# A change to a kernel

A Trainium2 kernel in raw Bass. Each change is traced through the code before it is run; then its result is given, and at the end why.

## The inputs

From the reference program:

~~~python
D_MODEL = 1024
BATCH = 1
SEQ = 1024
DEPTH = 2
DEC_BATCH = 8
DEC_SEQ = 16
PAST_LEN = 2048
CHUNK = 64
HEAD_DIM = 64
ROPE_THETA = 10000.0
NORM_EPS = 1e-6
Q_BLOCK = 128
NEG_INF = -1e30
SCALE = HEAD_DIM ** -0.5
A_Q_HEADS = 8
A_KV_HEADS = 2
A_GROUP = A_Q_HEADS // A_KV_HEADS
WINDOW = 128
WINDOW_CHUNKS = WINDOW // CHUNK
B_HEADS = 4
C_HEADS = 16
FORGET_BIAS_CENTER = 4.0
D_FF = -(-(8 * D_MODEL) // (3 * 256)) * 256
N_EVEN = (DEPTH + 1) // 2
N_ODD = DEPTH // 2
A_Q_W = A_Q_HEADS * HEAD_DIM
A_KV_W = A_KV_HEADS * HEAD_DIM
B_QK_W = 2 * B_HEADS * HEAD_DIM
B_V_W = B_HEADS * 2 * HEAD_DIM
AB_IN = A_Q_W + 2 * A_KV_W + 2 * B_QK_W + B_V_W
AB_OUT = A_Q_W + B_V_W
AB_SPLITS = (A_Q_W, A_Q_W + A_KV_W, A_Q_W + 2 * A_KV_W, A_Q_W + 2 * A_KV_W + B_QK_W, A_Q_W + 2 * A_KV_W + 2 * B_QK_W)
C_W = C_HEADS * HEAD_DIM
C_IN = 3 * C_W + C_HEADS
kernel_name = 'hybrid_streaming_encoder_step'
_drawn_inputs = setup_inputs
def setup_inputs(seed: int = 0) -> dict:
    key = jax.random.key(seed)
    ks = jax.random.split(key, 20)
    def nrm(k, shape, scale=1.0):
        return jax.random.normal(k, shape, jnp.float32) * scale
    win = min(WINDOW, PAST_LEN)
    return {
        'x_prompt': nrm(ks[0], (BATCH, SEQ, D_MODEL)),
        'x_sample': nrm(ks[1], (DEC_BATCH, DEC_SEQ, D_MODEL)),
        'cache_a_k': nrm(ks[2], (N_EVEN, DEC_BATCH, win, A_KV_HEADS, HEAD_DIM)),
        'cache_a_v': nrm(ks[3], (N_EVEN, DEC_BATCH, win, A_KV_HEADS, HEAD_DIM)),
        'cache_b_k': nrm(ks[4], (N_EVEN, DEC_BATCH, PAST_LEN, 2 * B_HEADS, HEAD_DIM)),
        'cache_b_v': nrm(ks[5], (N_EVEN, DEC_BATCH, PAST_LEN, B_HEADS, 2 * HEAD_DIM)),
        'cache_c_k': nrm(ks[6], (N_ODD, DEC_BATCH, PAST_LEN, C_HEADS, HEAD_DIM)),
        'cache_c_v': nrm(ks[7], (N_ODD, DEC_BATCH, PAST_LEN, C_HEADS, HEAD_DIM)),
        'cache_c_logf': jax.nn.log_sigmoid(FORGET_BIAS_CENTER + nrm(ks[8], (N_ODD, DEC_BATCH, PAST_LEN, C_HEADS))),
        'norm_gains': 1.0 + nrm(ks[9], (DEPTH, 4, D_MODEL), 0.02),
        'w_ab_in': nrm(ks[10], (N_EVEN, D_MODEL, AB_IN), D_MODEL ** -0.5),
        'w_ab_out': nrm(ks[11], (N_EVEN, AB_OUT, D_MODEL), AB_OUT ** -0.5),
        'a_sinks': nrm(ks[12], (N_EVEN, A_Q_HEADS), 0.5),
        'b_lambda': nrm(ks[13], (N_EVEN, 4, HEAD_DIM), 0.1),
        'b_subln': 1.0 + nrm(ks[14], (N_EVEN, 2 * HEAD_DIM), 0.02),
        'w_c_in': nrm(ks[15], (N_ODD, D_MODEL, C_IN), D_MODEL ** -0.5),
        'c_forget_bias': FORGET_BIAS_CENTER + nrm(ks[16], (N_ODD, C_HEADS), 0.1),
        'w_c_out': nrm(ks[17], (N_ODD, C_W, D_MODEL), C_W ** -0.5),
        'w_ffn_in': nrm(ks[18], (DEPTH, D_MODEL, 2 * D_FF), D_MODEL ** -0.5),
        'w_ffn_out': nrm(ks[19], (DEPTH, D_FF, D_MODEL), D_FF ** -0.5),
    }
def setup_inputs(seed=0):
    import zlib
    import numpy as np
    out = dict(_drawn_inputs(seed))
    spreads = {}
    factors = {'a_sinks': 8.0, 'b_lambda': 3.737, 'b_subln': 2.94}
    for name, (base, spread) in spreads.items():
        noise = np.random.default_rng([zlib.crc32(name.encode()), seed]).standard_normal(out[name].shape)
        drawn = base * np.exp(spread * noise) if base else spread * noise
        out[name] = __import__('jax').numpy.asarray(drawn.astype(out[name].dtype))
    for name, factor in factors.items():
        out[name] = (out[name] * factor).astype(out[name].dtype)
    return out
~~~

## The kernel

This version passes the check below. Parts that the changes do not touch are left out, as marked.

~~~python
import math
from contextlib import ExitStack, contextmanager
import numpy as np
import concourse.bass as bass
from concourse import mybir
F32 = mybir.dt.float32
F32R = mybir.dt.float32r
BF16 = mybir.dt.bfloat16
ALU = mybir.AluOpType
ACT = mybir.ActivationFunctionType
AX = mybir.AxisListType
P = 128
# ... lines 13 to 15 left out
TILES_P = PROMPT // P
TILES = TILES_P + 1
TOKENS = TILES * P
STREAMS, FRAMES, PAST = 8, 16, 2048
# ... lines 20 to 33 left out
def rows(ap, count=P):
    return bass.AP(ap.tensor, ap.offset, [[0, count]] + [list(x) for x in ap.ap[1:]])
class Stage:
# ... lines 37 to 39 left out
        self.before = self.nc.snapshot_sems()
# ... lines 41 to 49 left out
    def sem(self, name):
        return self.nc.alloc_semaphore(f"{self.name}_{name}")
# ... lines 52 to 64 left out
AB_PIECES = ((KA, 256), (QA, 512), (QB, 512), (KB, 512), (VB, 512))
AB_TURNED = (P, 512, 512, 512, 0)
AB_ROWS = (D, 0, 512, D + P)
AB_KEYS = (KA, KB)
def project_ab(nc, name, x_tile, gain, w, tables, q_hi, q_lo, q_sample, v, k_rows_out, v_rows_out, direct):
# ... lines 70 to 78 left out
    with Stage(nc, name) as st:
# ... lines 80 to 82 left out
        ident, minus_half = st.sb("ident", [P, P]), st.sb("minus_half", [P, 1])
# ... lines 84 to 107 left out
        def value_stores(s):
# ... lines 109 to 111 left out
            src = z[:, s % 2, AB_TURNED[c]:AB_PIECES[c][1]]
# ... lines 113 to 214 left out
        def _(act):
# ... lines 216 to 236 left out
            def columns_high(s):
# ... lines 238 to 241 left out
                dst = cols_hi[:, r % 2, 0:blocks]
# ... lines 243 to 387 left out
        ident = st.sb("ident", [P, P])
# ... lines 389 to 673 left out
def prompt_attention(nc, name, trips, q_rows, k_rows, v_cols, o_cols, hi, lo, y, o, dv, window=False,
                     causal=False, sinks=None, b_lambda=None, ck=None):
    units = 2 * TILES_P
    diff = b_lambda is not None
    first = [max(0, t - 1) if window else 0 for t in range(TILES_P)]
    count = [t + 1 - first[t] for t in range(TILES_P)]
# ... lines 680 to 692 left out
    with Stage(nc, name) as st:
# ... lines 694 to 703 left out
        ident = st.sb("ident", [P, P])
# ... lines 705 to 709 left out
        turned = st.ps("turned", [P, 2, 4, P])
# ... lines 711 to 713 left out
        scores_done, top_done, neg_done, exp_done, turned_done, pv_done, inv_done, out_done = (
            st.sem(n) for n in ("scores_done", "top_done", "neg_done", "exp_done", "turned_done",
# ... lines 716 to 718 left out
        if sinks is not None:
            sink, neg_sink = st.sb("sink", [P, 2]), st.sb("neg_sink", [P, 2])
            sink_exp = st.sb("sink_exp", [P, 4])
            neg_sink_done, sink_exp_done, total_done = (
                st.sem(n) for n in ("neg_sink_done", "sink_exp_done", "total_done"))
        if diff:
            lam = st.sb("lam", [P, 4, DH])
            lam_sum, lam_exp, neg_lam = st.sb("lam_sum", [P, 2]), st.sb("lam_exp", [P, 2]), st.sb("neg_lam", [P, 1])
            lam_loaded, lam_done, lam_exp_done = (st.sem(n) for n in ("lam_loaded", "lam_done", "lam_exp_done"))
# ... lines 728 to 811 left out
        def _(pe):
            pe.nop().then_inc(pv_done, 4)
            pe.wait_ge(setup, 9)
            def score(i, j):
# ... lines 816 to 823 left out
                for a in range(0, width, 512):
                    b = min(a + 512, width)
                    query, key = slice(t * P, (t + 1) * P), slice(first[t] * P + a, first[t] * P + b)
# ... lines 827 to 862 left out
        def copy_group(eng, i, j, odd):
            e, r, t = place(j)
            for g, a, b in unit_groups[r]:
# ... lines 866 to 869 left out
                dst, src = probs_t[:, j % 4, a:b, :], turned[:, odd, 0:b - a, :]
                if odd:
                    eng.activation(dst, src, ACT.Copy).then_inc(copied[1], 1)
                else:
                    eng.tensor_copy(dst, src).then_inc(copied[0], 1)
# ... lines 875 to 906 left out
        def _(dve):
# ... lines 908 to 910 left out
            if diff:
                dve.wait_ge(lam_loaded, 16)
                for x in range(2):
                    dve.tensor_tensor_reduce(lam[:, 2 * x, :], lam[:, 2 * x, :], lam[:, 2 * x + 1, :], 1.0, 0.0,
                                             ALU.mult, ALU.add, lam_sum[:, x:x + 1]).then_inc(lam_done, 1)
                dve.wait_ge(lam_exp_done, 1)
                dve.tensor_scalar(neg_lam[:], lam_exp[:, 1:2], lam_exp[:, 0:1], -LAM_INIT, ALU.subtract,
                                  ALU.add).then_inc(lam_done, 1)
# ... lines 919 to 921 left out
            def maximum(i, j):
                e, r, t = place(j)
                n = units * i + j
                if sinks is not None and r == 0:
                    dve.wait_ge(loaded[e], 16 * n_loads * i + 16 * n_loads)
                    dve.tensor_scalar(neg_sink[:, e:e + 1], sink[:, e:e + 1], -1.0, None,
                                      ALU.mult).then_inc(neg_sink_done, 1)
# ... lines 929 to 940 left out
            def output(i, j):
# ... lines 942 to 944 left out
                per = 1
                if sinks is not None:
                    dve.wait_ge(sink_exp_done, 4 + n + 1)
                    dve.tensor_tensor(total_j, total_j, sink_exp[:, j % 4:j % 4 + 1], ALU.add).then_inc(total_done, 1)
# ... lines 949 to 954 left out
                dst, src = out[:, e, t, :], pv[:, j % 2, 0:dv]
                if diff and e == 1:
                    dve.tensor_scalar(src, src, inv_j, neg_lam[:], ALU.mult, ALU.mult).then_inc(lam_done, 1)
# ... lines 958 to 960 left out
                    dve.tensor_tensor(dst, src, out[:, 0, t, :], ALU.add).then_inc(out_done, 1)
                else:
                    if r == 0 and not diff:
                        dve.wait_ge(stored[e], 16 * i + 16)
                    dve.tensor_scalar(dst, src, inv_j, None, ALU.mult).then_inc(out_done, 1)
# ... lines 966 to 981 left out
def joint_attention(nc, name, groups, hi, lo, k_first, v, v_cols, dv, q_sample, q_first, k_cache, v_cache, k_new, v_new,
                    o, o_first, ck=None, neg_c=None, row_mask=None, selector=None, row_odd=None, b_lambda=None):
    diff = b_lambda is not None
    S = TILES_P
    U = STREAMS * groups
    assert U == (2 * B_H if diff else C_H)
    width, bank = 4 * P, 512
    parts, per = 4, PAST // 4 // P
# ... lines 990 to 993 left out
    PG = [(a, min(a + 4, tiles)) for a in range(0, tiles, 4)]
    bank_of = (0, 1, 0, 0, 0)
    steps = S * U
    ring = 2
    Q = 32
# ... lines 999 to 1012 left out
    seq, count, emptied = {}, {}, {"act": 0, "dve": 0}
    engine_of = {}
    def use(key, engine, ops=1):
        seq[key] = len(seq)
        emptied[engine] += ops
        count[key], engine_of[key] = emptied[engine], engine
    def use_prompt(n):
        if n < steps:
            for g in range(len(group_of_step[n % S])):
                use(("p", n, g), "act")
    use_prompt(0)
    for u in range(U + 1):
        for s in range(S):
# ... lines 1026 to 1033 stand in the diff
    with Stage(nc, name) as st:
        q_rows_lo = P if ck is None else DH + 2
        q_hi, k_both = st.sb("q_hi", [P, 2, PROMPT], F32R), st.sb("k_both", [P, 2, PROMPT], F32R)
# ... lines 1037 to 1040 left out
        out, o_turn = st.sb("out", [P, TILES_P, P]), st.sb("o_turn", [P, 2 * P])
        ident, ident_b, mask = st.sb("ident", [P, P]), st.sb("ident_b", [P, P], BF16), st.sb("mask", [P, P], BF16)
# ... lines 1043 to 1045 left out
        turned = st.ps("turned", [P, ring, bank])
        pv = st.ps("pv", [P, bank])
        s_ps = st.ps("s_ps", [P, 2, bank])
        o_ps = s_ps[:, 1, 0:P]
        o_back = pv[:, 2 * P:]
        kc, vc = st.sb("kc", [P, 2, parts * per + 1, width]), st.sb("vc", [P, parts, per, width])
        new, turned_new = st.sb("new", [2 * Q, width]), st.sb("turned_new", [2 * Q, width])
        vn, kn, ktn = new[0:FRAMES], new[Q:], turned_new[Q:]
        q_all, q_blocks = st.sb("q_all", [P, 16, P // 2]), st.sb("q_blocks", [P, 8, 2, 2 * FRAMES])
        s_scores = st.sb("s_scores", [P, keys])
        s_probs = s_scores
# ... lines 1057 to 1059 left out
        o_rows = st.sb("o_rows", [P, P])
        qk_loaded, v_loaded, stored = st.sems("qk_loaded", 2), st.sems("v_loaded", 2), st.sems("stored", 4)
        kc_loaded, vc_loaded = st.sems("kc_loaded", 2 * parts), st.sems("vc_loaded", parts)
        (setup, turn_done, act_emptied, dve_emptied, scores_done, neg_done, exp_done, pv_done, inv_done, o_copied, back_done, out_done, pt_done, pt_copied) = (
# ... lines 1064 to 1072 stand in the diff
            lam = st.sb("lam", [P, 4, DH])
            lam_sum, lam_exp = st.sb("lam_sum", [P, 2]), st.sb("lam_exp", [P, 2])
            neg_lam, odd, weight = st.sb("neg_lam", [P, 2]), st.sb("odd", [P, 1]), st.sb("weight", [P, 1])
            inv_lam = st.sb("inv_lam", [P, S])
            o_first_head = st.sb("o_first_head", [P, 4, FRAMES])
            lam_loaded, lam_done, lam_exp_done, inv_lam_done, o_half = (
                st.sem(n) for n in ("lam_loaded", "lam_done", "lam_exp_done", "inv_lam_done", "o_half"))
        else:
# ... lines 1081 to 1083 left out
            bias_loaded, later_loaded = st.sems("bias_loaded", 2), st.sem("later_loaded")
# ... lines 1085 to 1096 left out
        def _(sp):
# ... lines 1098 to 1119 left out
            def store(k):
# ... lines 1121 to 1123 left out
                both = slice(a, b + 1, b - a)
                sp.wait_ge(out_done, 2 * (k + 1))
                sp.dma_start(o[0:PROMPT, c:c + P].rearrange("(t p) d -> p t d", p=P)[:, both],
                             out[:, both]).then_inc(stored[j], 16)
            def load_keys(u):
                if u >= 2:
                    sp.wait_ge(s_done, 2 * (u - 1))
                for x in range(parts):
                    sp.dma_start(kc[:, u % 2, 1 + per * x:1 + per * (x + 1)],
                                 k_cache[stream_of(u), x * span:(x + 1) * span, columns_of(u)].rearrange(
                                     "(t p) c -> p t c", p=P)).then_inc(kc_loaded[u % 2 * parts + x], 16)
            def load_new_keys(u):
                if u >= 1:
                    sp.wait_ge(ktn_done, u)
                sp.dma_start(kn[0:FRAMES], k_new[frames_of(u), columns_of(u)]).then_inc(new_loaded, 16)
            def load_bias(u):
                if diff:
                    return
                if u >= 2:
                    sp.wait_ge(s_done, 2 * (u - 1))
                    sp.wait_ge(turn_done, seq[("sn", u - 2)] + 1)
                first = stream_of(u) * C_H + 8 * (u // STREAMS)
                for a in range(4):
                    sp.dma_start(bias[Q * a:Q * a + 8, u % 2, 0:bank],
                                 neg_c[first:first + 8, a * bank:(a + 1) * bank]).then_inc(bias_loaded[u % 2], 16)
                sp.dma_start(bias[Q:Q + 8, u % 2, bank:], neg_c[first:first + 8, PAST:]).then_inc(bias_loaded[u % 2], 16)
            def load_values(u):
                if u >= 1:
                    sp.wait_ge(s_pv_done, u)
                sp.dma_start(vn[:], v_new[frames_of(u), columns_of(u)]).then_inc(vnew_loaded, 16)
                for x in range(parts):
                    sp.dma_start(vc[:, x], v_cache[stream_of(u), x * span:(x + 1) * span, columns_of(u)].rearrange(
                        "(t p) c -> p t c", p=P)).then_inc(vc_loaded[x], 16)
            def load_q(g):
# ... lines 1158 to 1160 left out
                for a in range(4):
                    sp.dma_start(q_all[Q * a:Q * a + Q], q_sample[first:first + width, streams].rearrange(
                        "(j p) n -> p j n", p=Q)).then_inc(q_loaded, 16)
# ... lines 1164 to 1171 left out
            if not diff:
                sp.dma_start(later[:], row_mask).then_inc(later_loaded, 16)
                for a in range(4):
                    sp.dma_start(select[Q * a:Q * a + 8], selector[0:8]).then_inc(later_loaded, 16)
# ... lines 1176 to 1200 left out
            for j in range(4):
                sp.wait_ge(stored[j], 16 * (U // 2))
            sp.wait_ge(dve_emptied, count[("fin", 0)])
            sp.wait_ge(act_emptied, count[("fin", 1)])
            sp.dma_start(o[PROMPT:TOKENS, o_first:o_first + pairs * P], s_out[:]).then_inc(s_stored, 16)
            sp.wait_ge(s_stored, 16)
# ... lines 1207 to 1247 left out
        def _(pe):
            def ring_slot(key):
                r = seq[key]
                if r >= ring:
                    old = key_at[r - ring]
                    pe.wait_ge(emptied_sem[engine_of[old]], count[old])
                return turned[:, r % ring]
            def wait_emptied(wanted):
                for engine in ("act", "dve"):
                    most = max([count[key] for key in wanted if engine_of[key] == engine], default=0)
                    if most:
                        pe.wait_ge(emptied_sem[engine], most)
            def score(n):
# ... lines 1261 to 1269 left out
                dst, query = scores_of(n), slice(t * P, (t + 1) * P)
# ... lines 1271 to 1274 left out
                pe.matmul(dst[:, size - P:size], ident_b[:], mask[:], start=False, stop=True).then_inc(scores_done, 1)
            def turn(n):
# ... lines 1277 to 1279 left out
                for g, (a, b) in enumerate(group_of_step[n % S]):
# ... lines 1281 to 1283 left out
                    last.then_inc(turn_done, 1)
            def attend(k):
# ... lines 1286 to 1295 left out
                for x in range(tile_at(2 * k + 1) + 1):
                    part = 0 if diff else x % 2 * dv
                    e = 0 if x <= t else 1
                    last = pe.matmul(pv[part:part + dv, e * P:2 * P], vp[:, h // 2 % 2, x, first:first + dv],
                                     probs_t[:, k % 2, x, e:2, :].rearrange("p e q -> p (e q)"),
                                     start=(x < P // dv), stop=(x > tile_at(2 * k + 1) - P // dv), skip_group_check=True)
                last.then_inc(pv_done, 1)
            def turn_back(k):
# ... lines 1304 to 1306 left out
                for e in range(2):
                    src = o_turn[:, e * P:(e + 1) * P]
                    if diff:
                        last = pe.transpose(o_back[:, e * P:(e + 1) * P], src, ident[:])
                    else:
# ... lines 1312 to 1326 stand in the diff
                                moving = kc[rows_a, u % 2, 0:parts * per, Q * hb:Q * hb + Q]
# ... lines 1328 to 1337 stand in the diff
                    if not diff:
                        pe.wait_ge(later_loaded, 80)
                pe.wait_ge(ktn_done, u + 1)
                pe.wait_ge(q_done, 2 * (u + 1))
                if not diff:
                    pe.wait_ge(bias_loaded[u % 2], 80 * (u // 2 + 1))
                slot = ring_slot(("sn", u))
                for step in range(4 if diff else 5):
                    for c in range(4):
                        hb = 4 * c + step
                        if step < 4:
                            weights, moving = q_blocks[Q:2 * Q, hb // 2, hb % 2], ktn[:, Q * hb:Q * hb + FRAMES]
                        else:
                            weights, moving = select[Q:2 * Q, Q * c:Q * c + Q], bias[Q:2 * Q, u % 2, bank:]
                        last = pe.matmul(slot[Q * c:Q * c + Q, 0:FRAMES], weights, moving, start=(step == 0),
                                         stop=(diff and step == 3), skip_group_check=True, tile_position=(Q, Q * c))
                if not diff:
                    last = pe.matmul(slot[:, 0:FRAMES], ident[:], later[:], start=False, stop=True, skip_group_check=True)
                last.then_inc(turn_done, 1)
# ... lines 1357 to 1363 stand in the diff
                    m = P if t < tiles - 1 else FRAMES
                    c = (t - a) * P
                    last = pe.transpose(s_ps[0:m, bank_of[gi], c:c + P], s_probs[:, t * P:t * P + m], ident[:])
                last.then_inc(pt_done, 1)
# ... lines 1368 to 1374 stand in the diff
                    new = t == tiles - 1
                    m = FRAMES if new else P
                    if new:
                        pe.wait_ge(pt_copied, len(PG) * (u + 1))
                    elif t % per == 0:
                        pe.wait_ge(vc_loaded[t // per], 16 * (u + 1))
                    for j in range(4):
                        values = vn[:, j * P:(j + 1) * P] if new else vc[:, t // per, t % per, j * P:(j + 1) * P]
                        last = pe.matmul(o_ps[32 * j:32 * j + 32, :], s_probs_t[0:m, t, 32 * j:32 * j + 32], values,
                                         start=(t == 0), stop=new, skip_group_check=True)
                if part == 1:
# ... lines 1386 to 1392 stand in the diff
            score(2)
            turn(0)
            for u in range(U + 1):
                for s in range(S):
# ... lines 1397 to 1399 left out
                    if u < U and s == 5:
                        score_new(u)
                    if 1 <= u <= U:
                        for gi in probs_at[s]:
                            turn_probs(u - 1, gi)
                    if n % 2 == 1:
                        attend((n - 1) // 2)
# ... lines 1407 to 1424 stand in the diff
        def copy_turned(eng, key, dst, src):
            eng.wait_ge(turn_done, seq[key] + 1)
            if engine_of[key] == "act":
                eng.activation(dst, src, ACT.Copy).then_inc(act_emptied, 1)
            else:
                eng.tensor_copy(dst, src).then_inc(dve_emptied, 1)
        def copy_prompt(eng, n):
# ... lines 1432 to 1434 left out
            for g, (a, b) in enumerate(group_of_step[n % S]):
                key = ("p", n, g)
# ... lines 1437 to 1440 left out
        def copy_probs(act, u, gi):
            a, b = PG[gi]
            m = P if b < tiles else FRAMES
            act.wait_ge(pt_done, len(PG) * u + gi + 1)
            if u:
                act.wait_ge(s_pv_done, u)
            act.activation(s_probs_t[0:m, a:b, :], s_ps[0:m, bank_of[gi], 0:(b - a) * P].rearrange("p (t q) -> p t q", q=P),
                           ACT.Copy).then_inc(pt_copied, 1)
        @block.scalar
        def _(act):
            def exponential(n):
# ... lines 1452 to 1454 left out
                if n >= 2:
                    act.wait_ge(turn_done, last_use(n - 2) + 1)
# ... lines 1457 to 1461 left out
            def copy_output(k):
                if not 0 <= k < pairs_p:
                    return
                act.wait_ge(pv_done, k + 1)
# ... lines 1466 to 1478 stand in the diff
                copy_turned(act, ("sn", u), s_scores[:, PAST:], turned[:, seq[("sn", u)] % ring, 0:FRAMES])
            def exponential_sample(u, half):
                act.wait_ge(s_neg_done, u + 1)
                if u:
                    act.wait_ge(s_inv_done, u)
                part = slice(0, PAST // 2) if half == 0 else slice(PAST // 2, keys)
                act.activation(s_probs[:, part], s_scores[:, part], ACT.Exp, bias=s_neg[:, 3:4],
# ... lines 1486 to 1490 left out
            exponential(1)
            copy_prompt(act, 0)
# ... lines 1493 to 1510 stand in the diff
                        for gi in probs_at[s]:
                            copy_probs(act, u - 1, gi)
# ... lines 1513 to 1516 left out
                    if u < U and s == 5:
                        copy_new_scores(u)
            copy_turned(act, ("fin", 1), s_out[:, pairs * P // 2:], turned[:, seq[("fin", 1)] % ring, 0:pairs * P // 2])
        @block.vector
        def _(dve):
# ... lines 1522 to 1528 left out
            def invert(n):
# ... lines 1530 to 1535 left out
                if diff and h % 2 == 1:
                    dve.wait_ge(inv_done, n + 1)
                    dve.tensor_scalar(inv_lam[:, n % S:n % S + 1], inv_n, neg_lam[:, 0:1], None,
                                      ALU.mult).then_inc(inv_lam_done, 1)
            def output(k):
# ... lines 1541 to 1550 left out
                for e in range(2):
                    n = 2 * k + e
                    src = o_back[:, e * dv:(e + 1) * dv]
                    if second:
                        dst = out[:, tile_at(n)]
                        dve.scalar_tensor_tensor(out=dst, in0=src, scalar=inv_lam[:, n % S:n % S + 1], in1=dst,
                                                 op0=ALU.mult, op1=ALU.add).then_inc(out_done, 1)
                    else:
                        first = 0 if diff else h % 2 * dv
                        dve.tensor_scalar(out[:, tile_at(n), first:first + dv], src, inv[:, n % S:n % S + 1], None,
                                          ALU.mult).then_inc(out_done, 1)
            def blocks(u):
                if u % 4 == 0:
                    dve.wait_ge(q_loaded, 64 * (u // 4 + 1))
                if u:
                    dve.wait_ge(s_done, 2 * u)
                frames = slice(u % 4 * FRAMES, (u % 4 + 1) * FRAMES)
                for hd in range(2):
                    dve.tensor_copy(q_blocks[:].rearrange("p (c e) b n -> p c e b n", e=2)[:, :, hd, :, FRAMES * hd:FRAMES * (hd + 1)],
                                    q_all[:, :, frames].rearrange("p (c e b) n -> p c e b n", e=2, b=2)[:, :, hd],
                                    ).then_inc(q_done, 1)
            def turn_keys(u, t):
                if u < U:
                    dve.wait_ge(kc_loaded[u % 2 * parts + t // per], 16 * (u // 2 + 1))
                    if u or t:
                        dve.wait_ge(kt_done, parts * per * u + t)
                    dve.transpose(kc[:, u % 2, t, :], kc[:, u % 2, t + 1, :]).then_inc(kt_done, 1)
            def turn_new(u):
                dve.wait_ge(new_loaded, 16 * (u + 1))
                if u:
# ... lines 1581 to 1591 stand in the diff
                if x == 1:
                    dve.wait_ge(s_max_done, 3 * u + 3)
                    dve.tensor_reduce(s_neg[:, 3:4], s_neg[:, 0:3], AX.X, ALU.min).then_inc(s_neg_done, 1)
            def inverse_sample(u):
                dve.wait_ge(s_exp_done, 2 * (u + 1))
                dve.tensor_tensor(s_total[:, 0:1], s_total[:, 0:1], s_total[:, 1:2], ALU.add).then_inc(s_total_done, 1)
                dve.wait_ge(s_total_done, u + 1)
                dve.reciprocal(s_inv[:, u % 2:u % 2 + 1], s_total[:, 0:1]).then_inc(s_inv_done, 1)
            def scale_output(u):
# ... lines 1601 to 1626 stand in the diff
                    dve.tensor_tensor_reduce(lam[:, 2 * x, :], lam[:, 2 * x, :], lam[:, 2 * x + 1, :], 1.0, 0.0,
                                             ALU.mult, ALU.add, lam_sum[:, x:x + 1]).then_inc(lam_done, 1)
            def weights_lambda():
                dve.wait_ge(lam_exp_done, 1)
                for x in range(2):
                    dve.tensor_scalar(neg_lam[:, x:x + 1], lam_exp[:, 1:2], lam_exp[:, 0:1], -LAM_INIT - x, ALU.subtract,
                                      ALU.add).then_inc(lam_done, 1)
                dve.wait_ge(lam_done, 4)
                dve.tensor_scalar(weight[:], odd[:], neg_lam[:, 1:2], 1.0, ALU.mult, ALU.add).then_inc(lam_done, 1)
# ... lines 1636 to 1639 left out
            for u in range(U + 1):
                for s in range(S):
                    n = S * u + s
                    if n % 2 == 1:
                        output((n - 3) // 2)
# ... lines 1645 to 1650 stand in the diff
                    if u < U and s == 3:
                        turn_new(u)
                    if u < U and s == 4:
# ... lines 1654 to 1656 left out
                    if 1 <= u <= U and s == 1:
                        maximum_sample(u - 1, 0)
                        maximum_sample(u - 1, 1)
                    if 1 <= u <= U and s == 4:
                        inverse_sample(u - 1)
                    if diff and u == 0 and s == 6:
                        products_lambda()
                    if diff and u == 1 and s == 0:
                        weights_lambda()
# ... lines 1666 to 1673 stand in the diff
    trios = [(0, 3), (3, 6), (6, STREAMS)]
    fours = [(0, 4), (4, STREAMS)]
    with Stage(nc, name) as st:
        kc, vc = st.sb("kc", [P, STREAMS, P]), st.sb("vc", [P, STREAMS, P])
        kn, vn = st.sb("kn", [FRAMES, STREAMS, P]), st.sb("vn", [FRAMES, STREAMS, P])
        kt = st.sb("kt", [P, STREAMS, keys])
        q_all = st.sb("q_all", [P, A_GROUP, P])
        q_blocks = st.sb("q_blocks", [P, STREAMS, P])
        probs = st.sb("probs", [P, STREAMS, keys])
        probs_t, probs_tn = st.sb("probs_t", [P, STREAMS, P]), st.sb("probs_tn", [FRAMES, STREAMS, P])
# ... lines 1684 to 1687 left out
        ident = st.sb("ident", [P, P])
        k_ps, s_ps, p_ps = st.ps("k_ps", [P, 3, 512]), st.ps("s_ps", [P, 3, 512]), st.ps("p_ps", [P, 2, 512])
        pn_ps, o_ps, back = k_ps, s_ps, s_ps[:, 2]
        (setup, k_loaded, v_loaded, q_loaded, sink_loaded, sink_done, q_done, k_turned, kt_done, s_done, top_done,
         neg_done, sink_top_done, exp_done, sink_exp_done, total_done, inv_done, norm_done, p_turned, pt_done, pv_done,
         o_done, o_turned, out_done, stored) = (st.sem(n) for n in (
# ... lines 1694 to 1721 left out
        def _(pe):
            pe.wait_ge(setup, 3)
            pe.wait_ge(k_loaded, 32)
            for a, b in trios:
                for x in range(a, b):
                    turned = keys_of(k_ps, x)
# ... lines 1728 to 1731 left out
            for g, (a, b) in enumerate(trios):
                pe.wait_ge(kt_done, g + 1)
                for x in range(a, b):
                    last = pe.matmul(keys_of(s_ps, x), q_blocks[:, x], kt[:, x], start=True, stop=True)
                last.then_inc(s_done, 1)
# ... lines 1737 to 1744 left out
            for h, (a, b) in enumerate(fours):
                pe.wait_ge(pt_done, 2 * (h + 1))
                pe.wait_ge(exp_done, STREAMS)
# ... lines 1748 to 1757 left out
        def _(act):
# ... lines 1759 to 1765 left out
            for h, (a, b) in enumerate(fours):
                act.wait_ge(p_turned, h + 1)
                act.activation(probs_t[:, a:b], p_ps[:, h].rearrange("p (b q) -> p b q", q=P), ACT.Copy).then_inc(pt_done, 1)
                act.activation(probs_tn[:, a:b], pn_ps[0:FRAMES, h].rearrange("p (b q) -> p b q", q=P),
                               ACT.Copy).then_inc(pt_done, 1)
        @block.vector
        def _(dve):
            dve.wait_ge(setup, 3)
            dve.wait_ge(q_loaded, 32)
            for kv in range(A_KV):
                part = slice(DH * kv, DH * kv + DH)
                dve.tensor_scalar(q_blocks[part, :, DH * kv:DH * kv + DH].rearrange("p b (g f) -> p b g f", f=FRAMES),
                                  q_all[part].rearrange("p g (b f) -> p b g f", f=FRAMES), 1.0, None,
                                  ALU.mult).then_inc(q_done, 1)
            for g, (a, b) in enumerate(trios):
                dve.wait_ge(k_turned, g + 1)
                dve.tensor_copy(kt[:, a:b], trio(k_ps, g)).then_inc(kt_done, 1)
            dve.wait_ge(sink_loaded, 16 * A_Q)
            dve.tensor_scalar(neg_sink[:], sink[:], -1.0, None, ALU.mult).then_inc(sink_done, 1)
            dve.wait_ge(sink_done, 1)
            for g, (a, b) in enumerate(trios):
                dve.wait_ge(s_done, g + 1)
                dve.tensor_reduce(top[:, a:b], trio(s_ps, g), AX.X, ALU.max, negate=True).then_inc(top_done, 1)
# ... lines 1789 to 1791 left out
                dve.tensor_scalar(sink_top[:, a:b], neg_top[:, a:b], sink[:], None, ALU.add).then_inc(sink_top_done, 1)
            for g, (a, b) in enumerate(trios):
                dve.wait_ge(sink_exp_done, g + 1)
                dve.wait_ge(exp_done, b)
                dve.tensor_tensor(total[:, a:b], total[:, a:b], sink_exp[:, a:b], ALU.add).then_inc(total_done, 1)
# ... lines 1797 to 1799 left out
                for x in range(a, b):
                    dve.tensor_scalar(probs[:, x], probs[:, x], inv[:, x:x + 1], None, ALU.mult).then_inc(norm_done, 1)
            for h, (a, b) in enumerate(fours):
                dve.wait_ge(pv_done, h + 1)
                for kv in range(A_KV):
                    part = slice(DH * kv, DH * kv + DH)
                    dve.tensor_scalar(out_t[part, :, a * FRAMES:b * FRAMES].rearrange("p g (b f) -> p b g f", f=FRAMES),
                                      o_ps[part, h].rearrange("p (b a g f) -> p b a g f", b=b - a, a=A_KV, f=FRAMES)[:, :, kv],
                                      1.0, None, ALU.mult).then_inc(o_done, 1)
# ... lines 1809 to 1811 left out
def merge(nc, name, o, w, gain, x_in, x_out, gain_next, ht_hi, ht_lo, load_next, subnorm=None):
    with Stage(nc, name) as st:
# ... lines 1814 to 1819 left out
        ident, minus_half = st.sb("ident", [P, P]), st.sb("minus_half", [P, B_H])
        total, inv, total_x, inv_x = (st.sb(n, [P, TILES]) for n in ("total", "inv", "total_x", "inv_x"))
        turned, turned_h = st.ps("turned", [P, 2, KT // 2, P]), st.ps("turned_h", [P, 2, KT // 2, P])
# ... lines 1823 to 1825 left out
        (setup, g_loaded, whi_done, wlo_done, turned_done, hi_done, lo_done, mm_done, total_done,
         inv_done, z_done, sum_done, total_x_done, inv_x_done, h_done, h_turned, hhi_done, hlo_done) = (
             st.sem(n) for n in (
# ... lines 1829 to 1831 left out
        if subnorm is not None:
# ... lines 1833 to 1835 left out
            sub_total_done, sub_inv_done, sub_done = (st.sem(n) for n in ("sub_total_done", "sub_inv_done", "sub_done"))
# ... lines 1837 to 1872 left out
        def _(pool):
# ... lines 1874 to 1887 left out
            def add(t):
                pool.wait_ge(x_loaded[t % 2], 16 * (t // 2 + 1))
                pool.wait_ge(z_done, t + 1)
                pool.tensor_tensor(z[:, t % 2], z[:, t % 2], x[:, t % 2], ALU.add).then_inc(sum_done, 1)
# ... lines 1892 to 2069 left out
def feed_forward(nc, name, x_in, ht_hi, ht_lo, first_raw, first_loaded, w_in, w_out, gain, x_out, gain_next=None):
# ... lines 2071 to 2073 left out
    with Stage(nc, name) as st:
# ... lines 2075 to 2097 left out
        turned = gate[:, 0:2].rearrange("p a (k n) -> p a k n", n=P)
        ident, minus_half = st.sb("ident", [P, P]), st.sb("minus_half", [P, 1])
# ... lines 2100 to 2136 left out
        def _(act):
# ... lines 2138 to 2152 left out
            def pair(i, more):
# ... lines 2154 to 2194 left out
        def _(dve):
# ... lines 2196 to 2214 left out
            def pair(i, more):
# ... lines 2216 to 2225 left out
            def add(i, t):
# ... lines 2227 to 2469 left out
~~~

## The check

Each version is built for the chip and then run in the instruction-level simulator with its race detector on. The run must end, and the outputs must be finite and agree with the reference within bounds. A version can fail by a data race, a semaphore race, a deadlock, NaN or inf, wrong values, a read of memory that it has not written, or a refusal by the build. The simulator fills memory that was never written with NaN and refuses most reads of bytes that still belong to an earlier tile. The race detector takes semaphore waits and drains, with what follows from them, as order. Queue order serves between TensorE's matmuls and transposes, except in the row-tile case below; on another engine it does not order a compute instruction's write after an earlier compute instruction's read, whatever the distance. It also counts as data races, when nothing orders them, two engines on one PSUM bank and 32-partition quadrant, reads included; two matmuls from different row tiles of one tiling mode into one bank and quadrant; and two Pool instructions in which different Q7 cores both read or both write the same 16 partitions, the cores being counted from each operand's start partition. A wait on an engine's compute instruction covers its earlier compute instructions. Most reads of SBUF or PSUM bytes last written under another tensor's name are refused, padding included.

## Change 1, to the kernel above

~~~diff
--- before.py
+++ after.py
@@ -1026,8 +1026,9 @@
             use_prompt(S * u + s + 1)
             if u < U and s == 5:
                 use(("sn", u), "act")
-            if 1 <= u <= U and s == 7:
-                use(("ot", u - 1), "dve", 1 if diff else 2)
+            if u < U and s == 7:
+                use(("sk", u, 0), "act")
+                use(("sk", u, 1), "act")
     use(("fin", 0), "dve")
     use(("fin", 1), "act")
     key_at = {r: key for key, r in seq.items()}
@@ -1064,9 +1065,10 @@
             st.sem(n) for n in ("setup", "turn_done", "act_emptied", "dve_emptied", "scores_done", "neg_done",
                                 "exp_done", "pv_done", "inv_done", "o_copied", "back_done", "out_done", "pt_done", "pt_copied"))
         (q_loaded, new_loaded, vnew_loaded, q_done, kt_done, ktn_done, s_done, s_copied, s_max_done, s_neg_done, s_exp_done, s_total_done, s_inv_done, s_pv_done,
-         scaled, s_stored) = (st.sem(n) for n in (
+         scaled, ot_done, ot_copied, s_stored) = (st.sem(n) for n in (
              "q_loaded", "new_loaded", "vnew_loaded", "q_done", "kt_done", "ktn_done", "s_done", "s_copied", "s_max_done", "s_neg_done", "s_exp_done", "s_total_done",
-             "s_inv_done", "s_pv_done", "scaled", "s_stored"))
+             "s_inv_done", "s_pv_done", "scaled", "ot_done", "ot_copied", "s_stored"))
+        out_ops = 1 if diff else 2
         emptied_sem = {"act": act_emptied, "dve": dve_emptied}
         n_qk_loads = 6 if ck is None else 7
         if diff:
@@ -1312,15 +1314,16 @@
                         held = DH if tile_at(2 * k + e) == 0 else P
                         last = pe.matmul(o_back[:, e * DH:(e + 1) * DH], src[0:held], halves[0:held], start=True, stop=True)
                 last.then_inc(back_done, 1)
-            def score_keys(u, pair):
-                if pair == 0:
-                    pe.wait_ge(kt_done, parts * per * (u + 1))
-                    if u:
-                        pe.wait_ge(scaled, u)
-                pe.wait_ge(s_copied, 4 * u + 2 * pair)
-                for step in range(4 if diff else 5):
+            def score_keys(u):
+                pe.wait_ge(kt_done, parts * per * (u + 1))
+                if u:
+                    pe.wait_ge(scaled, u)
+                    pe.wait_ge(ot_copied, out_ops * u)
+                banks = [ring_slot(("sk", u, 0)), ring_slot(("sk", u, 1)), s_ps[:, 0], s_ps[:, 1]]
+                n_steps = 4 if diff else 5
+                for step in range(n_steps):
                     for c in range(4):
-                        for a in (2 * pair, 2 * pair + 1):
+                        for a in range(4):
                             rows_a, hb = slice(Q * a, Q * a + Q), 4 * c + step
                             if step < 4:
                                 weights = q_blocks[rows_a, hb // 2, hb % 2]
@@ -1328,10 +1331,11 @@
                             else:
                                 weights = select[rows_a, Q * c:Q * c + Q]
                                 moving = bias[rows_a, u % 2, 0:bank].rearrange("p (t r) -> p t r", r=Q)
-                            last = pe.matmul(s_ps[Q * c:Q * c + Q, a % 2].rearrange("p (t r) -> p t r", r=Q), weights, moving,
-                                             start=(step == 0), stop=(step == (3 if diff else 4)), skip_group_check=True,
+                            last = pe.matmul(banks[a][Q * c:Q * c + Q].rearrange("p (t r) -> p t r", r=Q), weights, moving,
+                                             start=(step == 0), stop=(step == n_steps - 1), skip_group_check=True,
                                              tile_position=(Q * a, Q * c))
-                last.then_inc(s_done, 1)
+                            if step == n_steps - 1 and c == 3:
+                                last.then_inc(turn_done if a < 2 else s_done, 1)
             def score_new(u):
                 if u == 0:
                     pe.wait_ge(setup, 14)
@@ -1357,7 +1361,7 @@
             def turn_probs(u, gi):
                 a, b = PG[gi]
                 pe.wait_ge(s_exp_done, 2 * u + (1 if b <= per * 2 else 2))
-                pe.wait_ge(s_copied, 4 * (u + 1))
+                pe.wait_ge(s_copied, 2 * (u + 1))
                 if gi >= 2:
                     pe.wait_ge(pt_copied, len(PG) * u + (1, 3, 4)[gi - 2])
                 for t in range(a, b):
@@ -1368,7 +1372,7 @@
             def attend_sample(u, part):
                 pe.wait_ge(pt_copied, len(PG) * u + (2, 4)[part])
                 if part == 0:
-                    pe.wait_ge(s_copied, 4 * (u + 1))
+                    pe.wait_ge(s_copied, 2 * (u + 1))
                 else:
                     pe.wait_ge(vnew_loaded, 16 * (u + 1))
                 for t in ((range(0, 2 * per), range(2 * per, tiles))[part]):
@@ -1386,7 +1390,8 @@
                     last.then_inc(s_pv_done, 1)
             def turn_output(u):
                 pe.wait_ge(scaled, u + 1)
-                pe.transpose(ring_slot(("ot", u))[:, 0:P], o_rows[:], ident[:]).then_inc(turn_done, 1)
+                pe.wait_ge(pt_copied, len(PG) * (u + 1))
+                pe.transpose(s_ps[:, 0, 0:P], o_rows[:], ident[:]).then_inc(ot_done, 1)
             pe.wait_ge(setup, 10)
             score(0)
             score(1)
@@ -1407,18 +1412,18 @@
                     if 1 <= u <= U and s == 5:
                         turn_probs(u - 1, 4)
                         attend_sample(u - 1, 1)
-                    if u < U and s >= 6:
-                        score_keys(u, s - 6)
+                    if u < U and s == 7:
+                        score_keys(u)
                     if n % 2 == 0:
                         turn_back((n - 2) // 2)
                     if 1 <= u <= U and s == 4:
                         attend_sample(u - 1, 0)
                         turn_probs(u - 1, 2)
-                    if 1 <= u <= U and s == 7:
+                    if 1 <= u <= U and s == 6:
                         turn_output(u - 1)
             for part in range(2):
                 slot = ring_slot(("fin", part))
-                wait_emptied([("ot", U - 1)])
+                pe.wait_ge(ot_copied, out_ops * U)
                 for j in range(pairs // 2):
                     last = pe.transpose(slot[:, j * P:(j + 1) * P], out_t[:, part * pairs // 2 + j, :], ident[:])
                 last.then_inc(turn_done, 1)
@@ -1466,13 +1471,17 @@
                 if k >= 1:
                     act.wait_ge(back_done, k)
                 act.activation(o_turn[:], pv[:, 0:2 * P], ACT.Copy).then_inc(o_copied, 1)
-            def copy_scores(u, pair):
-                act.wait_ge(s_done, 2 * u + pair + 1)
+            def copy_scores(u, a):
+                if a < 2:
+                    act.wait_ge(turn_done, seq[("sk", u, a)] + 1)
+                else:
+                    act.wait_ge(s_done, 2 * (u + 1))
                 if u:
                     act.wait_ge(pt_done, len(PG) * u)
-                for a in (2 * pair, 2 * pair + 1):
-                    act.activation(s_scores[:, 0:PAST].rearrange("p (t a r) -> p a t r", a=4, r=Q)[:, a],
-                                   s_ps[:, a % 2].rearrange("p (t r) -> p t r", r=Q), ACT.Copy).then_inc(s_copied, 1)
+                dst = s_scores[:, 0:PAST].rearrange("p (t a r) -> p a t r", a=4, r=Q)[:, a]
+                src = turned[:, seq[("sk", u, a)] % ring] if a < 2 else s_ps[:, a - 2]
+                act.activation(dst, src.rearrange("p (t r) -> p t r", r=Q), ACT.Copy).then_inc(
+                    act_emptied if a < 2 else s_copied, 1)
             def copy_new_scores(u):
                 if u:
                     act.wait_ge(pt_done, len(PG) * u)
@@ -1493,18 +1502,20 @@
             for u in range(U + 1):
                 for s in range(S):
                     n = S * u + s
-                    if u < U and s == 7:
-                        copy_scores(u, 0)
                     exponential(n + 2)
                     if n % 2 == 0:
                         copy_output((n - 2) // 2)
                     if u >= 1 and s == 3:
                         exponential_sample(u - 1, 1)
+                    if u >= 1 and s == 0:
+                        copy_scores(u - 1, 0)
+                        copy_scores(u - 1, 1)
                     copy_prompt(act, n + 1)
                     if diff and u == 0 and s == 7:
                         exponential_lambda()
                     if u >= 1 and s == 0:
-                        copy_scores(u - 1, 1)
+                        copy_scores(u - 1, 2)
+                        copy_scores(u - 1, 3)
                     if u >= 1 and s == 2:
                         exponential_sample(u - 1, 0)
                     if u >= 1:
@@ -1581,11 +1592,13 @@
                     dve.wait_ge(turn_done, seq[("sn", u - 1)] + 1)
                 dve.transpose(ktn, kn).then_inc(ktn_done, 1)
             def maximum_sample(u, x):
-                dve.wait_ge(s_copied, 4 * u + 2 * x + 2)
+                if x == 0:
+                    dve.wait_ge(act_emptied, count[("sk", u, 1)])
+                else:
+                    dve.wait_ge(s_copied, 2 * (u + 1))
                 if u and x == 0:
                     dve.wait_ge(s_exp_done, 2 * u)
                 if x == 0:
-                    dve.wait_ge(act_emptied, count[("sn", u)])
                     dve.tensor_reduce(s_neg[:, 2:3], s_scores[:, PAST:], AX.X, ALU.max, negate=True).then_inc(s_max_done, 1)
                 part = s_scores[:, 0:PAST].rearrange("p (t x n) -> p x t n", x=2, n=2 * Q)[:, x]
                 dve.tensor_reduce(s_neg[:, x:x + 1], part, AX.XY, ALU.max, negate=True).then_inc(s_max_done, 1)
@@ -1601,26 +1614,26 @@
                 dve.wait_ge(s_pv_done, u + 1)
                 dve.wait_ge(s_inv_done, u + 1)
                 if u:
-                    dve.wait_ge(turn_done, seq[("ot", u - 1)] + 1)
+                    dve.wait_ge(ot_done, u)
                 if diff:
                     dve.tensor_scalar(o_rows[:], o_ps, s_inv[:, u % 2:u % 2 + 1], weight[:], ALU.mult,
                                       ALU.mult).then_inc(scaled, 1)
                 else:
                     dve.tensor_scalar(o_rows[:], o_ps, s_inv[:, u % 2:u % 2 + 1], None, ALU.mult).then_inc(scaled, 1)
             def copy_out(u):
-                key, g = ("ot", u), u // STREAMS
-                o_turn = turned[:, seq[key] % ring, 0:P].rearrange("p (j e f) -> p j e f", j=4, e=2)
-                dve.wait_ge(turn_done, seq[key] + 1)
+                g = u // STREAMS
+                o_turn = s_ps[:, 0, 0:P].rearrange("p (j e f) -> p j e f", j=4, e=2)
+                dve.wait_ge(ot_done, u + 1)
                 if diff:
                     dve.tensor_copy(o_first_head[:], o_turn[:, :, 0, :]).then_inc(o_half, 1)
                     dve.wait_ge(o_half, u + 1)
                     dve.tensor_tensor(out_t[:, 4 * g:4 * g + 4, frames_of(u)], o_first_head[:], o_turn[:, :, 1, :],
-                                      ALU.add).then_inc(dve_emptied, 1)
+                                      ALU.add).then_inc(ot_copied, 1)
                 else:
                     for hd in range(2):
                         part = slice(DH * hd, DH * hd + DH)
                         dve.tensor_scalar(out_t[part, 4 * g:4 * g + 4, frames_of(u)], o_turn[part, :, hd, :], 1.0, None,
-                                          ALU.mult).then_inc(dve_emptied, 1)
+                                          ALU.mult).then_inc(ot_copied, 1)
             def products_lambda():
                 dve.wait_ge(lam_loaded, 32)
                 for x in range(2):
@@ -1645,6 +1658,8 @@
                     if 1 <= u <= U and s == 6:
                         scale_output(u - 1)
                     maximum(n + 3)
+                    if 1 <= u <= U and s == 7:
+                        copy_out(u - 1)
                     turns = turns_at(u, s)
                     for v, t in turns[:len(turns) // 2]:
                         turn_keys(v, t)
@@ -1666,8 +1681,6 @@
                     invert(n)
                     for v, t in turns[len(turns) // 2:]:
                         turn_keys(v, t)
-                    if 1 <= u <= U and s == 7:
-                        copy_out(u - 1)
             copy_turned(dve, ("fin", 0), s_out[:, 0:pairs * P // 2], turned[:, seq[("fin", 0)] % ring, 0:pairs * P // 2])
 def sample_window(nc, name, q_sample, k_cache, v_cache, k_new, v_new, sinks, o):
     keys = WIN + FRAMES
~~~

### Trace

1. Hunks in order.
- `use` table: `("ot", u-1)` on dve goes; `("sk", u, 0)` and `("sk", u, 1)` on act come at `s == 7`.
- Semaphores `ot_done`, `ot_copied`; `out_ops` is 1 or 2.
- `score_keys(u)`: one call over four banks, two ring slots plus `s_ps[:, 0]`, `s_ps[:, 1]`; increments split between `turn_done` and `s_done`.
- `turn_probs`, `attend_sample`: wait `s_copied` at `2 * (u + 1)`.
- `turn_output`: writes `s_ps[:, 0, 0:P]`, at `s == 6`; `score_keys` only at `s == 7`; "fin" waits `ot_copied`.
- ACT `copy_scores(u, a)`: a = 0, 1 from the ring, 2, 3 from `s_ps`; all at `s == 0` of the next trip.
- DVE `maximum_sample` waits; `scale_output` waits `ot_done`; `copy_out` reads `s_ps` bank 0 and moves earlier within `s == 7`.

2. Does the ring order match on PE and ACT? With S = 8, at (u, 7) the table registers prompt step 8u+8, then sk0, sk1; at (u+1, 0) it registers step 8u+9. ACT does `copy_prompt(act, n + 1)` with n+1 = 8u+8 at (u, 7), then at (u+1, 0) `copy_scores(u - 1, 0)` and `(u - 1, 1)` before `copy_prompt` of 8u+9. At s = 5 the prompt copy precedes `copy_new_scores`, as "sn" follows in the table. The `act_emptied` counts therefore fall in table order. On PE the `turn` call of the loop is in left-out lines; `score_keys` follows them in the body, and its last step increments `turn_done` for a = 0, then 1, matching seq sk0, sk1.

3. Do the two slots collide? sk0 and sk1 have consecutive seq numbers, so `r % ring` gives both banks, one each. Each `ring_slot` waits for the key two places back, always an ACT key. At u = U-1 no prompt step is registered (8U is not below `steps`), and the wait falls on earlier keys. After that come fin0 and fin1, whose old keys are sk(U-1, 0) and sk(U-1, 1); both counts are reached by ACT at (U, 0). The only dve key left is fin0, count 1, which agrees with SP's `sp.wait_ge(dve_emptied, count[("fin", 0)])`.

4. Can PE and ACT wait on each other? At (u, 7) PE may need the copy of step 8u+8. ACT reaches it after `exponential(8u+9)`, whose scores belong to earlier steps. At (u+1, 0) PE's turn of step 8u+9 needs the sk copies; ACT issues them after `exponential` and `copy_output((n - 2) // 2)`, whose attend is `(n - 1) // 2` from the previous odd step. The sk copies wait `turn_done`, already issued by PE at (u, 7), and `pt_done` of an earlier trip. Copies 2 and 3 stand behind `copy_prompt(n + 1)`, which PE can feed once sk0 and sk1 are emptied. No cycle.

5. Can PE and DVE? `turn_output(u-1)` at the end of (u, 6) needs `scaled` = u, from DVE early in (u, 6), which needs `s_pv_done` of PE (u, 5) and `s_inv_done` from s = 4. `score_keys(u)` at (u, 7) needs `ot_copied` = out_ops·u; DVE's `copy_out(u - 1)` at (u, 7) follows `output((n - 3) // 2)`, whose `turn_back` PE issued at the preceding even step, and `maximum(n + 3)`, whose score belongs to the left-out lines ahead of `score_keys`. The new `copy_out` position precedes that step's key turns, so a late key load for those turns cannot hold it. No cycle appears in the printed lines.

6. Is `s_ps` free when written?
- Bank 0 by `turn_output(u)`: the last readers are ACT's `copy_probs` groups 0, 2, 3, 4; `pt_copied` at 5(u+1) covers all five groups.
- DVE's `copy_out` reads bank 0 after `ot_done` u+1, hence after those ACT reads too.
- Banks 0 and 1 by `score_keys(u)`: `ot_copied` out_ops·u ends the bank 0 read, `scaled` u ends the read of `o_ps` in bank 1, and group 1's copy was awaited by `attend_sample`.
- Afterwards `turn_probs(u, 0)` waits `s_copied` 2(u+1), that is both ACT copies from `s_ps`. For u = 0 that is 2, for u = 1 it is 4; two increments per trip agree.
The Trainium skill's PSUM page makes collisions a matter of bank × quadrant, reads included; each pair of engines here is ordered through a semaphore.

7. Row tiles. The old code put row tiles a and a+2 in one bank with a wait between. Now `banks[a]` is distinct for all four a, with `tile_position=(Q * a, Q * c)`: each bank and quadrant gets one row tile only. A ring bank that earlier held "sn" output from row tile Q is reached only through the `ring_slot` wait on an ACT copy. `start=(step == 0)` fires once for each (c, a), and the clear is per bank × quadrant, as the skill's PSUM page states, so no partial sum of another group is lost. The output is 16 × 32 = 512 fp32 columns, exactly one bank.

8. `s_done`: a = 2 and a = 3 each give one, so 2 per trip, as before. Does the value 2u prove that the matmuls on a = 0, 1 are over? At the last step with c = 3 the order is a = 0, 1, 2, 3, and TensorE matmuls complete in program order by the skill's TensorE page. So `load_keys`, `load_bias` and `blocks`, which wait 2(u-1) or 2u, stay sound.

9. Maxima. x = 0 reads columns of a = 0, 1 (n = 64 = two runs of 32) and waits `count[("sk", u, 1)]`. The dropped wait for `("sn", u)` is implied: "sn" has a smaller count on the same ACT semaphore. x = 1 waits `s_copied` 2(u+1), covering a = 2, 3. Both sit at s = 1, after the ACT copies of s = 0.

10. Rewriting `s_scores`: `copy_scores` retains `pt_done` at 5u, which ends PE's transposes, themselves after the exponentials and maxima. `copy_new_scores` is unaltered.

11. WAR on DVE's small tiles. `o_rows`: `scale_output(u)` waits `ot_done` u, the transpose of trip u-1. `o_first_head`: is the write in `copy_out(u)` ordered after the read in `copy_out(u-1)`? The ring wait that supplied this is gone. The new chain is `ot_copied` out_ops·u, awaited by PE in `score_keys(u)` at (u, 7), then `turn_output(u)` at (u+1, 6), then `ot_done` u+1, awaited by DVE. The write is ordered. `o_half` at u+1 still orders the half copy before the add.

12. End and operands. At u = U, `turn_output(U-1)` and `copy_out(U-1)` run at s = 6 and 7, and "fin" waits `ot_copied` out_ops·U: one or two increments for each of U trips, so `out_t` is whole. PSUM reads by ACT and DVE in fp32 are legal; shapes [P, 16, 32] agree between source and destination. `score_keys(0)` relies on `later_loaded`, `bias_loaded` and `q_done`, all awaited by `score_new(0)` at s = 5. No tensor is added, so space is unaltered.

13. Weighing. Every candidate fault closed: ring order, deadlock, bank sharing, and the lost ring wait. The riskiest new access is the transpose into `s_ps[:, 0, 0:P]`, shared with the probability groups and the next scores; `pe.wait_ge(pt_copied, len(PG) * (u + 1))` and `pe.wait_ge(ot_copied, out_ops * u)` close it. What remains is the left-out lines, such as the exact place of `turn` in the loop. The forecast is a pass.

Verdict before the run: it passes the check (chance of passing: 88 in 100).

### Result

The version passed the check. It also gave the right result on a Trainium2 chip.

## Why change 1 passed

A near version deadlocked:

~~~text
DeadlockException: Deadlock detected!
simulate(): machine quiescent with 19 timeline(s) still parked — deadlock:
  core 0 I-10478: parked on SemWait { wait: SyncWait { sync_type: semaphore, id: 96, ant_name: Some("barrier_Pool_Activation_PE_DVE_SP_gather"), wait_mode: sem_ge_imm, wait_value: Some(4), wait_reg: None }, receive_overhead_ns: 8 }
  core 0 I-5530: parked on SemWait { wait: SyncWait { sync_type: semaphore, id: 139, ant_name: Some("jb_ktn_done"), wait_mode: sem_ge_imm, wait_value: Some(2), wait_reg: None }, receive_overhead_ns: 0 }
[cut]
~~~

From that version to this one (the hunks that bear on the fault; 4 others are left out):

~~~diff
--- before.py
+++ after.py
@@ -1332,7 +1333,8 @@
                                 moving = bias[rows_a, u % 2, 0:bank].rearrange("p (t r) -> p t r", r=Q)
                             last = pe.matmul(banks[a][Q * c:Q * c + Q].rearrange("p (t r) -> p t r", r=Q), weights, moving,
-                                             start=(step == 0), stop=(step == (3 if diff else 4)), skip_group_check=True,
+                                             start=(step == 0), stop=(step == n_steps - 1), skip_group_check=True,
                                              tile_position=(Q * a, Q * c))
-                last.then_inc(s_done, 1)
+                            if step == n_steps - 1 and c == 3:
+                                last.then_inc(turn_done if a < 2 else s_done, 1)
             def score_new(u):
                 if u == 0:
@@ -1471,5 +1473,8 @@
                 act.activation(o_turn[:], pv[:, 0:2 * P], ACT.Copy).then_inc(o_copied, 1)
             def copy_scores(u, a):
-                act.wait_ge(s_done, u + 1)
+                if a < 2:
+                    act.wait_ge(turn_done, seq[("sk", u, a)] + 1)
+                else:
+                    act.wait_ge(s_done, 2 * (u + 1))
                 if u:
                     act.wait_ge(pt_done, len(PG) * u)
~~~

The riskiest point is giving the two score banks places in the ring. Every `use` takes a sequence number, and `copy_turned` and other users wait `turn_done` at `seq[key] + 1`. So each registered key must add exactly one to `turn_done`, in table order. That rule comes from the code.

Here `("sk", u, 0)` and `("sk", u, 1)` take two numbers per trip, and `last.then_inc(turn_done if a < 2 else s_done, 1)` pays for both on the last step. PE finishes matmuls in program order by the Trainium skill's TensorE page, so the two increments land in the order a = 0, 1. `copy_scores` then waits `turn_done` for a < 2 and `s_done` for the rest.

The near version kept `last.then_inc(s_done, 1)` alone. After trip 0, `turn_done` is two behind the table, so a wait for a later ring key asks for two increments too many. ACT would hold its copy, PE would run out of emptied slots in the ring of 2, and DVE would not reach `turn_new(1)`. The message fits: I-5530 waits for `jb_ktn_done` 2, likely `load_new_keys(2)` or `score_new(1)`. It names a victim; which wait stalled first is likely, not printed.

The bank 0 transpose is kept apart by `pe.wait_ge(pt_copied, len(PG) * (u + 1))` and `pe.wait_ge(ot_copied, out_ops * u)`.

The trace in hindsight. The forecast was right. Step 2 decided it: it matched the two `turn_done` increments with the numbers of sk0 and sk1, the very lines the near version lacked. Steps 3 to 5 followed the ring and the cross-engine waits from there. Step 2 rested on the unseen place of `turn` in the PE loop, and step 5 on the unseen place of the score that `maximum(n + 3)` needs. The pass settles both doubts for this program in the simulator; the separate chip run gave the right result.

To carry over. When new keys enter a ring whose waits are sequence positions, check that each key adds exactly one to the producer's semaphore, in the table's order.
